# A change to a kernel

A Trainium2 kernel in raw Bass. Each change is traced through the code before it is run; then its result is given, and at the end why.

## The inputs

From the reference program:

~~~python
D_MODEL = 1024
BATCH = 1
SEQ = 512
DEPTH = 2
DEC_BATCH = 8
DEC_SEQ = 8
PAST_LEN = 2048
PAGE_SIZE = 128
N_MIXERS = 2
N_MLA_LAYERS = (DEPTH + 1) // 2
N_GLA_LAYERS = DEPTH // 2
D_FF = 2816
FFN_RESID = 0.5
EPS = 1e-6
MLA_HEADS = 8
MLA_Q_LORA = 384
MLA_KV_LORA = 256
MLA_NOPE = 128
MLA_ROPE = 64
MLA_V = 128
MLA_SCALE = (MLA_NOPE + MLA_ROPE) ** -0.5
ROPE_THETA = 10000.0
Q_BLOCK = 128
GLA_HEADS = 4
GLA_DK = D_MODEL // 2 // GLA_HEADS
GLA_DV = D_MODEL // GLA_HEADS
GLA_GATE_RANK = 16
GLA_GATE_NORM = 16.0
GLA_CHUNK = 64
kernel_name = 'hybrid_mla_gla_macaron_step'
_drawn_inputs = setup_inputs
def setup_inputs(seed: int = 0) -> dict:
    key = jax.random.key(seed)
    ks = jax.random.split(key, 24)
    n_pages = PAST_LEN // PAGE_SIZE
    n_pool = (DEC_BATCH * n_pages * 5) // 4
    def w(k, shape, fan_in):
        return jax.random.normal(k, shape, jnp.float32) * fan_in ** -0.5
    def gain(k, shape):
        return 1.0 + 0.02 * jax.random.normal(k, shape, jnp.float32)
    return {
        'x_prompt': jax.random.normal(ks[0], (BATCH, SEQ, D_MODEL), jnp.float32),
        'x_sample': jax.random.normal(ks[1], (DEC_BATCH, DEC_SEQ, D_MODEL), jnp.float32),
        'cache_ckv': jax.random.normal(ks[2], (N_MLA_LAYERS, n_pool, PAGE_SIZE, MLA_KV_LORA), jnp.float32),
        'cache_kpe': jax.random.normal(ks[3], (N_MLA_LAYERS, n_pool, PAGE_SIZE, MLA_ROPE), jnp.float32),
        'state_gla': 0.5 * jax.random.normal(ks[4], (N_GLA_LAYERS, DEC_BATCH, GLA_HEADS, GLA_DK, GLA_DV), jnp.float32),
        'page_table': jax.random.permutation(ks[5], n_pool)[:DEC_BATCH * n_pages].reshape(DEC_BATCH, n_pages).astype(jnp.int32),
        'norm_g': gain(ks[6], (DEPTH, 6, D_MODEL)),
        'ffn_w_in': w(ks[7], (DEPTH, 2, D_MODEL, 2 * D_FF), D_MODEL),
        'ffn_w_out': w(ks[8], (DEPTH, 2, D_FF, D_MODEL), D_FF),
        'mla_w_down': w(ks[9], (N_MLA_LAYERS, D_MODEL, MLA_Q_LORA + MLA_KV_LORA + MLA_ROPE), D_MODEL),
        'mla_g_q': gain(ks[10], (N_MLA_LAYERS, MLA_Q_LORA)),
        'mla_w_uq': w(ks[11], (N_MLA_LAYERS, MLA_Q_LORA, MLA_HEADS * (MLA_NOPE + MLA_ROPE)), MLA_Q_LORA),
        'mla_g_kv': gain(ks[12], (N_MLA_LAYERS, MLA_KV_LORA)),
        'mla_w_uk': w(ks[13], (N_MLA_LAYERS, MLA_KV_LORA, MLA_HEADS, MLA_NOPE), MLA_KV_LORA),
        'mla_w_uv': w(ks[14], (N_MLA_LAYERS, MLA_KV_LORA, MLA_HEADS, MLA_V), MLA_KV_LORA),
        'mla_w_o': w(ks[15], (N_MLA_LAYERS, MLA_HEADS * MLA_V, D_MODEL), MLA_HEADS * MLA_V),
        'gla_w_in': w(ks[16], (N_GLA_LAYERS, D_MODEL, 2 * GLA_HEADS * GLA_DK + 2 * GLA_HEADS * GLA_DV), D_MODEL),
        'gla_w_gk1': w(ks[17], (N_GLA_LAYERS, D_MODEL, GLA_GATE_RANK), D_MODEL),
        'gla_w_gk2': w(ks[18], (N_GLA_LAYERS, GLA_GATE_RANK, GLA_HEADS * GLA_DK), GLA_GATE_RANK),
        'gla_b_gk': 0.1 * jax.random.normal(ks[19], (N_GLA_LAYERS, GLA_HEADS * GLA_DK), jnp.float32),
        'gla_g_norm': gain(ks[20], (N_GLA_LAYERS, GLA_DV)),
        'gla_w_o': w(ks[21], (N_GLA_LAYERS, GLA_HEADS * GLA_DV, D_MODEL), GLA_HEADS * GLA_DV),
    }
def setup_inputs(seed=0):
    import zlib
    import numpy as np
    out = dict(_drawn_inputs(seed))
    spreads = {}
    factors = {'mla_g_q': 2.794, 'gla_g_norm': 5.458}
    for name, (base, spread) in spreads.items():
        noise = np.random.default_rng([zlib.crc32(name.encode()), seed]).standard_normal(out[name].shape)
        drawn = base * np.exp(spread * noise) if base else spread * noise
        out[name] = __import__('jax').numpy.asarray(drawn.astype(out[name].dtype))
    for name, factor in factors.items():
        out[name] = (out[name] * factor).astype(out[name].dtype)
    return out
~~~

## The kernel

This version passes the check below. Parts that the changes do not touch are left out, as marked.

~~~python
from contextlib import ExitStack
import numpy as np
import concourse.bass as bass
from concourse import mybir
F32 = mybir.dt.float32
F32R = mybir.dt.float32r
ALU = mybir.AluOpType
ACT = mybir.ActivationFunctionType
AX = mybir.AxisListType
P = 128
D_MODEL, SEQ, DEC_BATCH, DEC_SEQ = 1024, 512, 8, 8
D_FF = 2816
EPS = 1e-6
FFN_RESID = 0.5
DT = D_MODEL // P
FT = D_FF // P
TOK = SEQ + DEC_BATCH * DEC_SEQ
HALF = TOK // 2
SLOTS = 3
SLOT_W = 8 * P
OUT_SPLIT = (8, 7, 7)
RING = 6
HEADS, NOPE, ROPE, VD = 8, 128, 64, 128
Q_LORA, KV_LORA = 384, 256
QT, KT = Q_LORA // P, KV_LORA // P
N_POOL, PAGE, PAST = 160, 128, 2048
PAGES = PAST // PAGE
MLA_SCALE = (NOPE + ROPE) ** -0.5
NEW = DEC_BATCH * DEC_SEQ
QR = HEADS * DEC_SEQ
QB = SEQ // P
ATT = HEADS * QB
MLA_IN = QT + KT + 1
MLA_BLOCKS = MLA_IN + HEADS + 2 + 2 + DT
MLA_UNITS = 2 * MLA_IN + 4 + 4 * HEADS + HEADS + 2 * QB + KT + 2 * DT
LOOK = 4
S_BANK = (0, 1, 6, 7)
PAIRS = DEC_BATCH // 2
GROUPS = PAGES // 4
SP_PAGES = 2
KEYS = 4 * PAGE
GH, DK, DV = 4, 128, 256
GATE_RANK, GATE_NORM = 16, 16.0
GATE_ONE = 32
GLA_IN = 1 + 2 * GH + 2 * DT
TT = 5
GLA_BLOCKS = GLA_IN + DT
LEVELS = 7
GLA_UNITS = 2 * GLA_IN + 4 * TT + TT + GH * (LEVELS + 1 + 4) + 2 * GH + 2 * DT
GLA_STORES = 1
STAGES = ["ffn", "mla", "ffn", "ffn", "gla", "ffn"]
PRE_GAIN = [0, 2, 4, 6, 8, 10]
POST_GAIN = [1, 3, 5, 7, 9, 11]
def hybrid_step(nc, io, stages=STAGES):
    pre_gain = PRE_GAIN
    post_gain = [None] + POST_GAIN
    with ExitStack() as ctx:
        def sem(name):
            return ctx.enter_context(nc.semaphore(name))
        at = [(nc.sbuf_base + 63) // 64 * 64]
        def sb(name, shape, dt=F32, offset=None):
            if offset is None:
                offset = at[0]
                at[0] += (int(np.prod(shape[1:])) * 4 + 31) // 32 * 32
            return nc.alloc_sbuf_tensor_at(name, shape, dt, offset=offset)
        psum = ctx.enter_context(nc.psum_tensor("psum", [P, 8, 512], F32))
# ... lines 67 to 74 left out
        raw = [sb(f"raw{i}", [P, SLOT_W]) for i in range(SLOTS)]
        w_hi = [sb(f"w_hi{i}", [P, SLOT_W], F32R) for i in range(SLOTS)]
        w_lo = [sb(f"w_lo{i}", [P, SLOT_W], F32R) for i in range(SLOTS)]
# ... lines 78 to 86 left out
        ident = sb("ident", [P, P])
# ... lines 88 to 124 left out
        C_W = PAGES * (KV_LORA + ROPE) * 4
# ... lines 126 to 159 left out
        SS = 6
# ... lines 161 to 166 left out
        masked_s = sb("masked_s", [NEW, 2, NEW], offset=work_at + 8 * SEQ)
        zmin = sb("zmin", [P, TT, GH * DK], offset=g_at + 24 * W4)
        lmask = sb("lmask", [P, LEVELS + 1, P], offset=tail_at)
        tri = sb("tri", [P, P + NEW], offset=tail_at + (LEVELS + 1) * P * 4)
        gc_at = tail_at + (LEVELS + 1) * P * 4 + (P + NEW) * 4
        glast = sb("glast", [P, GH, QB + DEC_BATCH], offset=gc_at)
        g_norm = sb("g_norm", [P, DV // P + DEC_BATCH], offset=gc_at + 192)
        eps_v = sb("eps_v", [P, 1], offset=gc_at + 192 + 64)
        assert gc_at + 192 + 96 <= nc.sbuf_usable_end, (gc_at, nc.sbuf_usable_end)
        s_h_in, s_const, s_gain = sem("s_h_in"), sem("s_const"), sem("s_gain")
        s_raw = [sem(f"s_raw{i}") for i in range(SLOTS)]
        s_hi, s_lo = sem("s_hi"), sem("s_lo")
        s_used = sem("s_used")
        s_unit, s_evicted = sem("s_unit"), sem("s_evicted")
        s_silu, s_gu, s_guhi, s_gulo = sem("s_silu"), sem("s_gu"), sem("s_guhi"), sem("s_gulo")
        s_sq, s_acc = sem("s_sq"), sem("s_acc")
        s_stat, s_root = sem("s_stat"), sem("s_root")
        s_rst, s_rpre = sem("s_rst"), sem("s_rpre")
        s_yn, s_hnew = sem("s_yn"), sem("s_hnew")
        s_xhi, s_xlo = sem("s_xhi"), sem("s_xlo")
        s_hsq, s_hacc = sem("s_hsq"), sem("s_hacc")
        s_out = sem("s_out")
        s_mla_c, s_ukt, s_uvf = sem("s_mla_c"), sem("s_ukt"), sem("s_uvf")
# ... lines 190 to 215 left out
        H = [slice(0, HALF), slice(HALF, TOK)]
        FB, FO = 2 * FT, DT * len(OUT_SPLIT)
        n_st = len(stages)
# ... lines 219 to 225 left out
        def pair_unit(j, hf):
            return 2 * hf + j if j < 2 else 2 * j + hf
        M_SUM = 2 * MLA_IN
        M_Q = M_SUM + 4
        M_K = M_Q + 4 * HEADS
        M_V = M_K + HEADS
        M_L = M_V + 2 * QB
        M_O = M_L + KT
# ... lines 234 to 253 left out
        for kind, _, _ in g_plan:
            g_unit.append(u)
            u += 2 if kind == "in" else 1
        G_SUM = u
        G_O = G_SUM + 2 * GH
        assert G_O + 2 * DT == GLA_UNITS, (G_O + 2 * DT, GLA_UNITS)
        gla_used = [3, 4] + [u + 2 for (kind, _, _), u in zip(g_plan, g_unit) if kind == "in"]
        N_X = GH * LEVELS
# ... lines 262 to 265 left out
        def x_of(i):
            return i // LEVELS, i % LEVELS
        def halves(tile, lv):
            b = P >> (lv + 1)
            n = TOK if lv >= 4 else SEQ
            v = tile[:, 0:n].rearrange("p (j c) -> p j c", c=2 * b)
            return v[:, :, 0:b], v[:, :, b:2 * b], v[:, :, b - 1:b].to_broadcast([P, n // (2 * b), b])
        def rows_of(t):
            return P if t < QB else NEW
        def load_pages(eng, u0, landed, lo, hi):
            eng.wait_ge(s_table, 16)
            eng.wait_ge(s_o, HEADS)
            eng.wait_ge(s_evicted, u0 + M_O)
            eng.wait_ge(s_qpes, HEADS)
            for b in range(DEC_BATCH):
                if b >= SLOTS:
                    eng.wait_ge(s_pv, b - SLOTS + 1)
                for g in range(GROUPS):
                    with eng.Fori(lo, hi) as i:
                        page = eng.value_load(table[0:1, bass.ds(PAGES * b + 4 * g + i, 1)], min_val=0,
                                              max_val=N_POOL - 1)
                        eng.dma_start(cache[b % SLOTS][:, 4 * g + i, :],
                                      io["cache"][page]).then_inc(landed[b % SLOTS][g], 16)
        blk = ctx.enter_context(nc.Block())
        @blk.sync
        def _(sp):
            sp.dma_start(h[:, :, H[0]], io["x_t"][:, :, H[0]]).then_inc(s_h_in, 16)
            sp.dma_start(gains[:, :], io["gains"]).then_inc(s_const, 16)
            def load(n, src, slot, width):
                if not (isinstance(n, int) and n < SLOTS):
                    sp.wait_ge(s_lo, n - (SLOTS - 1))
                sp.dma_start(raw[slot][:, 0:width], src).then_inc(s_raw[slot], 16)
            def ffn(st):
                b0, f = first_block[st], ffn_no[st]
                w_in, w_out = io["ffn_in"], io["ffn_out"]
                for j in range(2):
                    load(b0 + j, w_in[f, j], (b0 + j) % SLOTS, SLOT_W)
                    if st == 0 and j == 0:
                        sp.dma_start(h[:, :, H[1]], io["x_t"][:, :, H[1]]).then_inc(s_h_in, 16)
                with sp.Fori(0, (FB - 2) // 6) as i:
                    for j in range(6):
                        load(b0 + 2 + 6 * i + j, w_in[f, 2 + 6 * i + j], (b0 + 2 + j) % SLOTS, SLOT_W)
                b1 = b0 + FB
                with sp.Fori(0, DT) as m:
                    k0 = 0
                    for c, nk in enumerate(OUT_SPLIT):
                        load(b1 + 3 * m + c, w_out[f, m, :, k0 * P:(k0 + nk) * P], (b1 + c) % SLOTS, nk * P)
                        k0 += nk
            def mla(st):
                n0, u0 = first_block[st], first_unit[st]
                srcs = [io["mla_down"][j] for j in range(MLA_IN)] + [io["mla_uq"][j] for j in range(HEADS)]
                srcs += [io["mla_uk"][j] for j in range(2)] + [io["mla_uv"][j] for j in range(2)]
                srcs += [io["mla_wo"][m] for m in range(DT)]
                def load_n(j):
                    load(n0 + j, srcs[j], (n0 + j) % SLOTS, srcs[j].shape[1])
                for j in range(MLA_IN):
                    load_n(j)
                sp.dma_start(rope_tab[:, :], io["rope_tab"]).then_inc(s_mla_c, 16)
                sp.dma_start(mask[:, :], io["mask"]).then_inc(s_mla_c, 16)
                sp.dma_start(mla_g[:, :], io["mla_g"]).then_inc(s_mla_c, 16)
                sp.dma_start(table[:, :], io["page_table"]).then_inc(s_table, 16)
                for j in range(MLA_IN, MLA_IN + HEADS):
                    load_n(j)
                sp.wait_ge(s_evicted, u0 + M_SUM + 4)
                sp.dma_start(uk_t[:, :, :], io["mla_uk_t"]).then_inc(s_ukt, 16)
                sp.wait_ge(s_ckv, KT)
                sp.dma_start(io["ckv_t"], ckv[:, :, :]).then_inc(s_out, 16)
                sp.wait_ge(s_kpe, 1)
                sp.dma_start(io["kpe_t"], kpe[:, :]).then_inc(s_out, 16)
                for j in range(MLA_IN + HEADS, MLA_IN + HEADS + 4 + SLOTS):
                    load_n(j)
                load_pages(sp, u0, s_cache, 0, SP_PAGES)
                sp.wait_ge(s_score, GROUPS * DEC_BATCH)
                sp.dma_start(uv_f[:, :, :], io["mla_uv_f"]).then_inc(s_uvf, 16)
                for j in range(MLA_BLOCKS - DT + SLOTS, MLA_BLOCKS):
                    load_n(j)
            def gla(st):
                n0 = first_block[st]
                sp.wait_ge(s_lo, n0)
                for dst, name in ((lmask, "lmask"), (tri, "tri"), (g_norm, "g_norm")):
                    sp.dma_start(dst[:, :] if name != "lmask" else dst[:, :, :], io[name]).then_inc(g_const, 16)
                def load_n(j):
                    src = io["gla_in"][j] if j < GLA_IN else io["gla_wo"][j - GLA_IN]
                    load(n0 + j, src, (n0 + j) % SLOTS, SLOT_W)
                for j in range(4):
                    load_n(j)
                sp.wait_ge(s_rpre, 2 * st + 2)
                sp.dma_start(gk2[:, :], io["gk2"]).then_inc(g_const, 16)
                for j in range(4, GLA_IN + SLOTS):
                    load_n(j)
                sp.wait_ge(g_att, GH * LEVELS)
                sp.wait_ge(g_att_s, 3 * GH)
                for b in range(SS):
                    sp.dma_start(st_s[b][:, :, :], io["state_gla"][b]).then_inc(g_load[b], 16)
                sp.wait_ge(g_se, GH * QB)
                sp.dma_start(io["state_p"], state[0][:, :, :]).then_inc(s_out, 16)
                for b in range(DEC_BATCH):
                    sp.wait_ge(g_sne, 2 * (b + 1))
                    sp.dma_start(io["state_s"][b], st_s[b % SS][:, :, :]).then_inc(g_store[b % SS], 16)
                    if b + SS < DEC_BATCH:
                        sp.wait_ge(g_store[b % SS], 16)
                        sp.dma_start(st_s[b % SS][:, :, :], io["state_gla"][b + SS]).then_inc(g_load[b % SS], 16)
                for i in range(SS):
                    sp.wait_ge(g_store[i], 32 if i + SS < DEC_BATCH else 16)
                for j in range(GLA_IN + SLOTS, GLA_BLOCKS):
                    load_n(j)
            sp.dma_start(ident[:, :], io["ident"]).then_inc(s_const, 16)
            for st, kind in enumerate(stages):
                {"ffn": ffn, "mla": mla, "gla": gla}[kind](st)
            sp.wait_ge(s_hnew, 2 * DT * n_st)
            sp.dma_start(io["y_t"], h[:, :, :]).then_inc(s_out, 16)
            sp.wait_ge(s_out, 16 * (1 + 2 * stages.count("mla") + GLA_STORES * stages.count("gla")))
        @blk.scalar
        def _(act):
            def split_hi(slot, landed, used=None):
                act.wait_ge(s_raw[slot], landed)
                if used is not None:
                    act.wait_ge(*used)
                act.activation(w_hi[slot][:, :], raw[slot][:, :], ACT.Copy).then_inc(s_hi, 1)
            def landed(n):
                return 16 * (n // SLOTS + 1)
            def root(count, dst, hf):
                act.wait_ge(s_stat, count)
                act.activation(dst, bank[6 + hf][:, 0:HALF], ACT.Sqrt, bias=eps_d[:, 0:1]).then_inc(s_root, 1)
            def chain(b, hf, ks=range(DT)):
                for k in ks:
                    c = 2 * DT * b + DT * hf + k
                    if b == 0:
                        act.wait_ge(s_h_in, 16 * (hf + 1))
                        act.wait_ge(s_gain, 2)
                    else:
                        act.wait_ge(s_hnew, c - 2 * DT + 1)
                    gk = pre_gain[b] * DT + k
                    act.activation(x_hi[:, k, H[hf]], h[:, k, H[hf]], ACT.Identity,
                                   scale=gain_s[:, gk:gk + 1]).then_inc(s_xhi, 1)
                    if c >= 2:
                        act.wait_ge(s_hacc, c - 1)
                    act.activation(sqp[:, c % 2, :], h[:, k, H[hf]], ACT.Square).then_inc(s_hsq, 1)
            def roots_pre(st):
                root(stat_pre[st] + 1, r_pre[:, H[0]], 0)
                root(stat_pre[st] + 2, r_pre[:, H[1]], 1)
            def silu(u, hf):
                act.wait_ge(s_evicted, u + 1)
                act.activation(work[:, hf, :], work[:, hf, :], ACT.Silu).then_inc(s_silu, 1)
            def gate_hi(n, i, hf):
                act.wait_ge(s_gu, n + 1)
                act.activation(gu_hi[:, i, H[hf]], work[:, 2 + hf, :], ACT.Copy).then_inc(s_guhi, 1)
            def square(y, m, hf, ev, acc_n=None):
                act.wait_ge(s_evicted, ev)
                if acc_n is not None:
                    act.wait_ge(s_acc, acc_n)
                act.activation(work[:, hf, :], y[:, m, H[hf]], ACT.Square).then_inc(s_sq, 1)
# ... lines 418 to 436 left out
                def split_out(m, c):
                    n = n0 + c + 2
                    used = (s_unit, v0 + 2 * m) if c == 0 else (s_used, 2 * DT * f + 2 * m + c)
                    split_hi(n % SLOTS, landed(n) + 16 * m, used)
# ... lines 441 to 460 left out
            def mix_out(st, n0, v0):
                with act.Fori(0, 2) as i:
                    for m in range(3):
                        n = n0 + m + 2
                        split_hi(n % SLOTS, landed(n) + 16 * i, (s_unit, v0 + 2 * m + 6 * i))
                        for hf in range(2):
                            square(y_mix, m + 3 * i, hf, v0 + 2 * m + hf + 1 + 6 * i)
                a0, b = 2 * DT * st, st + 1
                n = n0 + DT
                split_hi(n % SLOTS, landed(n), (s_unit, v0 + 12))
                square(y_mix, 6, 0, v0 + 13)
                square(y_mix, 7, 0, v0 + 14, a0 + 13)
                root(stat_post[b] + 1, work[:, 2, :], 0)
                chain(b, 0, range(0, 4))
                split_hi((n + 1) % SLOTS, landed(n + 1), (s_unit, v0 + 15))
                chain(b, 0, range(4, 8))
                square(y_mix, 6, 1, v0 + 15)
                square(y_mix, 7, 1, v0 + 16, a0 + 15)
                root(stat_post[b] + 2, work[:, 3, :], 1)
                split_hi((n + 2) % SLOTS, landed(n + 2), (s_unit, v0 + 16))
                chain(b, 1)
            def mla(st):
                n0, u0 = first_block[st], first_unit[st]
                def split_n(j):
                    split_hi((n0 + j) % SLOTS, landed(n0 + j), (s_unit, u0 + mla_used[j - 3]))
# ... lines 486 to 505 left out
                def out_hi(hd):
                    act.wait_ge(s_o, hd + 1)
                    act.activation(x_hi[:, hd, 0:SEQ], bank[4 + hd % 2], ACT.Copy).then_inc(s_ohi, 1)
# ... lines 509 to 533 left out
                def pages(x):
                    for j in (1, 2):
                        act.wait_ge(s_tr, 3 * x + j + 1)
                        if x >= 2 and j == 1:
                            act.wait_ge(s_score, x - 1)
                        r = P if j == 1 else ROPE
                        act.activation(c_t[x % 2][0:r, j, :], bank[4 + j][0:r, :], ACT.Copy).then_inc(s_cta, 1)
# ... lines 541 to 563 left out
                mix_out(st, n0 + MLA_BLOCKS - DT, u0 + M_O)
            def gla(st):
                n0, u0 = first_block[st], first_unit[st]
                def split_n(j):
                    split_hi((n0 + j) % SLOTS, landed(n0 + j), (s_unit, u0 + gla_used[j - 3]))
                def level_exp(i):
                    if i < N_X:
                        hd, lv = x_of(i)
                        n = TOK if lv >= 4 else SEQ
                        act.wait_ge(g_dif, 2 * (i + 1))
                        act.activation(xl[i % 3][:, 0:n], xl[i % 3][:, 0:n], ACT.Exp).then_inc(g_exp, 1)
# ... lines 575 to 619 left out
                        u = u0 + G_SUM + 2 * hd + hf
                        act.wait_ge(s_unit, u + 1)
                        act.activation(o_r[:, hd, H[hf]], bank[u % RING][:, 0:HALF], ACT.Sqrt,
                                       bias=eps_v[:, 0:1]).then_inc(g_root, 1)
                for m in range(DT):
                    act.wait_ge(g_og, m + 1)
                    act.activation(x_hi[:, m, :], o_t[:, m, :], ACT.Copy).then_inc(g_ohi, 1)
                mix_out(st, n0 + GLA_IN, u0 + G_O)
            split_hi(0, 16)
            split_hi(1, 16)
            chain(0, 0)
            split_hi(2, 16)
            chain(0, 1)
            for st, kind in enumerate(stages):
                {"ffn": ffn, "mla": mla, "gla": gla}[kind](st)
        @blk.gpsimd
        def _(pool):
            def split_lo(slot, n1):
                pool.wait_ge(s_hi, n1)
                pool.tensor_tensor(w_lo[slot][:, :], raw[slot][:, :], w_hi[slot][:, :].bitcast(F32),
                                   ALU.subtract).then_inc(s_lo, 1)
            def low(n):
                split_lo(n % SLOTS, n + 1)
            def hacc(b, hf, ks=range(DT)):
                for k in ks:
                    c = 2 * DT * b + DT * hf + k
                    pool.wait_ge(s_hsq, c + 1)
                    if k == 0:
                        if b > 0:
                            pool.wait_ge(s_rst, 2 * (b - 1) + hf + 1)
                        pool.tensor_copy(acc[:, H[hf]], sqp[:, c % 2, :]).then_inc(s_hacc, 1)
                    else:
                        pool.wait_ge(s_hacc, c)
                        pool.tensor_tensor(acc[:, H[hf]], acc[:, H[hf]], sqp[:, c % 2, :], ALU.add).then_inc(s_hacc, 1)
            def ffn(st):
                b0 = first_block[st]
# ... lines 656 to 673 left out
            def mix_out(st, n0):
                with pool.Fori(0, 2) as i:
                    for m in range(3):
                        split_lo((n0 + m + 2) % SLOTS, n0 + m + 3 + 3 * i)
                low(n0 + DT)
                hacc(st + 1, 0, range(0, 4))
                low(n0 + DT + 1)
                hacc(st + 1, 0, range(4, 8))
                low(n0 + DT + 2)
                hacc(st + 1, 1)
            def mla(st):
                n0 = first_block[st]
                for j in range(3, MLA_BLOCKS - DT + 2):
                    low(n0 + j)
                load_pages(pool, first_unit[st], s_cache_p, SP_PAGES, 4)
                mix_out(st, n0 + MLA_BLOCKS - DT)
            def gla(st):
                n0 = first_block[st]
                def k_mul(i):
                    if i < N_X:
                        hd, lv = x_of(i)
                        pool.wait_ge(g_exp, i + 1)
                        first = halves(xl[i % 3], lv)[0]
                        pool.tensor_tensor(first, first, halves(qk[:, GH + hd, :], lv)[0], ALU.mult).then_inc(g_xk, 1)
                low(n0 + 3)
                xi = n_a = n_s = 0
                for (kind, a, c), u in zip(g_plan, g_unit):
# ... lines 701 to 705 left out
                    if kind == "lev":
# ... lines 707 to 709 left out
                        if c > 0:
                            pool.wait_ge(s_evicted, first_unit[st] + u + 1)
                            if c > 1:
                                pool.wait_ge(g_att, n_a)
                            pool.tensor_tensor(att_p[:, a, :], att_p[:, a, :], masked[:, n_a % 2, :], ALU.add).then_inc(g_att, 1)
                            n_a += 1
                    if kind == "levs" and c > 4:
                        pool.wait_ge(s_evicted, first_unit[st] + u + 1)
                        if c > 5:
                            pool.wait_ge(g_att_s, n_s)
                        pool.tensor_tensor(att_s[:, a, :], att_s[:, a, :], masked_s[:, n_s % 2, :], ALU.add).then_inc(g_att_s, 1)
                        n_s += 1
                pool.wait_ge(s_evicted, first_unit[st] + G_SUM)
                for hd in range(GH):
                    for b in range(DEC_BATCH):
                        last = pool.tensor_scalar(k_own[:, hd, b, :], kd_t[0:NEW, QB, hd * DK:(hd + 1) * DK],
                                                  g_norm[0:NEW, DV // P + b:DV // P + b + 1], None, ALU.mult)
                    last.then_inc(g_own, 1)
                mix_out(st, n0 + GLA_IN)
            low(0)
            low(1)
            hacc(0, 0)
            low(2)
            hacc(0, 1)
            for st, kind in enumerate(stages):
                {"ffn": ffn, "mla": mla, "gla": gla}[kind](st)
        @blk.vector
        def _(dve):
            dve.memset(ones[:, :], 1.0)
            dve.memset(eps_d[:, :], EPS * D_MODEL)
            dve.memset(eps_q[:, :], EPS * Q_LORA)
            dve.memset(eps_kv[:, :], EPS * KV_LORA)
            dve.memset(one_c[:, :], 1.0)
            dve.wait_ge(s_const, 32)
            dve.tensor_scalar(gain_s[:, :], gains[:, :], float(D_MODEL) ** 0.5, None, ALU.mult).then_inc(s_gain, 1)
            dve.wait_ge(s_gain, 1)
            for r in (1, 5, 7, 11):
                sl = slice(r * DT, (r + 1) * DT)
                last = dve.tensor_scalar(gain_s[:, sl], gain_s[:, sl], FFN_RESID, None, ALU.mult)
            last.then_inc(s_gain, 1)
            def x_low(b, hf, k):
                dve.wait_ge(s_xhi, 2 * DT * b + DT * hf + k + 1)
                gk = pre_gain[b] * DT + k
                dve.scalar_tensor_tensor(out=x_lo[:, k, H[hf]], in0=h[:, k, H[hf]], scalar=gain_s[:, gk:gk + 1],
                                         in1=x_hi[:, k, H[hf]].bitcast(F32), op0=ALU.mult,
                                         op1=ALU.subtract).then_inc(s_xlo, 1)
            def post(b, hf, y):
                rst = work[:, 2 + hf, :]
# ... lines 758 to 760 left out
                for k in range(DT + 2):
# ... lines 762 to 765 left out
                    if 1 <= k <= DT:
                        dve.wait_ge(s_yn, 2 * DT * (b - 1) + DT * hf + k)
                        dve.tensor_tensor(h[:, k - 1, H[hf]], h[:, k - 1, H[hf]], y[:, k - 1, H[hf]],
                                          ALU.add).then_inc(s_hnew, 1)
                    if k >= 2 and b < n_st:
                        x_low(b, hf, k - 2)
            def evict(u, dst, hf, bk, r=P):
                dve.wait_ge(s_unit, u + 1)
                dve.tensor_tensor(dst, bank[bk][0:r, 0:HALF], r_pre[0:r, H[hf]], ALU.mult).then_inc(s_evicted, 1)
            def r_ready(b, hf):
                dve.wait_ge(s_root, stat_pre[b] + hf + 1)
                dve.reciprocal(r_pre[:, H[hf]], r_pre[:, H[hf]]).then_inc(s_rpre, 1)
                dve.wait_ge(s_rpre, 2 * b + hf + 1)
            def out_unit(st, y, m, hf, u, bk, sq_n, acc_n):
                dve.wait_ge(s_unit, u + 1)
                dve.tensor_copy(y[:, m, H[hf]], bank[bk][:, 0:HALF]).then_inc(s_evicted, 1)
                dve.wait_ge(s_sq, sq_n)
                if acc_n is None:
                    dve.tensor_copy(acc[:, H[hf]], work[:, hf, :]).then_inc(s_acc, 1)
                else:
                    dve.wait_ge(s_acc, acc_n)
                    dve.tensor_tensor(acc[:, H[hf]], acc[:, H[hf]], work[:, hf, :], ALU.add).then_inc(s_acc, 1)
            def gate_up(q, hf, ev):
                dve.wait_ge(s_silu, q + 1)
                dve.wait_ge(s_evicted, ev)
                dve.tensor_tensor(work[:, 2 + hf, :], work[:, hf, :], work[:, 2 + hf, :], ALU.mult).then_inc(s_gu, 1)
            def gate_low(q, hf, pi):
                dve.wait_ge(s_guhi, q + 1)
                dve.tensor_tensor(gu_lo[:, pi, H[hf]], work[:, 2 + hf, :], gu_hi[:, pi, H[hf]].bitcast(F32),
                                  ALU.subtract).then_inc(s_gulo, 1)
            def ffn(st):
                u0, f = first_unit[st], ffn_no[st]
# ... lines 798 to 830 left out
            def mix_out(st, v0):
                a0 = 2 * DT * st
                for hf in range(2):
                    out_unit(st, y_mix, 0, hf, v0 + hf, (v0 + hf) % RING, a0 + hf + 1, None)
                for m in range(1, 6):
                    for hf in range(2):
                        n = 2 * m + hf
                        out_unit(st, y_mix, m, hf, v0 + n, (v0 + n) % RING, a0 + n + 1, a0 + n - 1)
                for hf in range(2):
                    for j in range(2):
                        n = 12 + 2 * hf + j
                        before = a0 + n if j else a0 + 11 + hf
                        out_unit(st, y_mix, 6 + j, hf, v0 + n, (v0 + n) % RING, a0 + n + 1, before)
                    post(st + 1, hf, y_mix)
            def mla(st):
                u0 = first_unit[st]
                for hf in range(2):
                    r_ready(st, hf)
                    for j in range(2):
                        u = u0 + pair_unit(j, hf)
                        evict(u, down[:, j, H[hf]], hf, u % RING)
                for j in range(2, MLA_IN):
                    for hf in range(2):
                        u = u0 + pair_unit(j, hf)
                        evict(u, down[:, j, H[hf]], hf, u % RING)
                dve.wait_ge(s_mla_c, 48)
                dve.wait_ge(s_evicted, u0 + 2 * MLA_IN)
                t_k = [work[0:ROPE, 2 * i:2 * i + 2, :].rearrange("p a b -> p (a b)") for i in range(2)]
                dve.tensor_tensor(t_k[0], down[0:ROPE, MLA_IN - 1, :], rope_tab[0:ROPE, :], ALU.mult).then_inc(s_rt, 1)
                dve.tensor_tensor(t_k[1], down[ROPE:P, MLA_IN - 1, :], rope_tab[ROPE:P, :], ALU.mult).then_inc(s_rt, 1)
                dve.tensor_scalar(mla_g[:, 0:QT], mla_g[:, 0:QT], float(Q_LORA) ** 0.5, None, ALU.mult).then_inc(s_mg, 1)
                dve.tensor_scalar(mla_g[:, QT:], mla_g[:, QT:], float(KV_LORA) ** 0.5, None, ALU.mult).then_inc(s_mg, 1)
                dve.wait_ge(s_rt, 2)
                dve.tensor_tensor(kpe[:, :], t_k[0], t_k[1], ALU.add).then_inc(s_kpe, 1)
                for j in range(2):
# ... lines 866 to 877 left out
                for j in range(QT):
                    dve.wait_ge(s_cqhi, j + 1)
                    dve.tensor_tensor(cq_lo[:, j, :], down[:, j, :], cq_hi[:, j, :].bitcast(F32),
                                      ALU.subtract).then_inc(s_cqlo, 1)
                for j in range(KT):
                    dve.wait_ge(s_kvhi, j + 1)
                    dve.tensor_tensor(kv_lo[:, j, :], ckv[:, j, :], kv_hi[:, j, :].bitcast(F32),
                                      ALU.subtract).then_inc(s_kvlo, 1)
                r = 0
                for hd in range(HEADS):
# ... lines 888 to 927 left out
                def out_low(hd):
                    dve.wait_ge(s_ohi, hd + 1)
                    dve.tensor_tensor(x_lo[:, hd, 0:SEQ], bank[4 + hd % 2], x_hi[:, hd, 0:SEQ].bitcast(F32),
                                      ALU.subtract).then_inc(s_olo, 1)
                for w in range(ATT + 1):
                    if w < ATT:
# ... lines 934 to 954 left out
                def pages(x):
                    dve.wait_ge(s_tr, 3 * x + 1)
                    if x >= 2:
                        dve.wait_ge(s_score, x - 1)
                    dve.tensor_copy(c_t[x % 2][:, 0, :], bank[4]).then_inc(s_ctv, 1)
# ... lines 960 to 1008 left out
            def gla(st):
# ... lines 1010 to 1027 left out
                def level_dif(i):
                    if i < N_X:
                        hd, lv = x_of(i)
                        x1, x2, _ = halves(xl[i % 3], lv)
                        g1, g2, ref = halves(cum[:, hd, :], lv)
                        if i >= 3:
                            dve.wait_ge(s_unit, u0 + lev_unit[i - 3] + 1)
                        dve.tensor_tensor(x1, ref, g1, ALU.subtract).then_inc(g_dif, 1)
                        dve.tensor_tensor(x2, g2, ref, ALU.subtract).then_inc(g_dif, 1)
                def q_mul(i):
                    if i < N_X:
                        hd, lv = x_of(i)
                        dve.wait_ge(g_exp, i + 1)
                        second = halves(xl[i % 3], lv)[1]
                        dve.tensor_tensor(second, second, halves(qk[:, hd, :], lv)[1], ALU.mult).then_inc(g_xq, 1)
# ... lines 1043 to 1051 left out
                for (kind, a, c), un in zip(g_plan, g_unit):
# ... lines 1053 to 1068 left out
                    if kind == "gate" and a == TT - 1:
                        for t in range(TT):
# ... lines 1071 to 1073 left out
                            dve.tensor_tensor(gate[0:r, t, :], zmin[0:r, t, :], gate[0:r, t, :],
                                              ALU.subtract).then_inc(g_gate, 1)
                    if kind == "cum":
                        if a < GH:
# ... lines 1078 to 1081 left out
                    if kind == "in" and a == 9:
                        dve.wait_ge(s_evicted, u)
                        for hd in range(GH):
                            dve.wait_ge(g_eg, TT + hd + 1)
                            dve.tensor_tensor(qg[:, hd, :], qg[:, hd, :], qk[:, hd, :], ALU.mult).then_inc(g_qg, 1)
                            for lo, hi, n in ((0, SEQ, P), (SEQ, TOK, DEC_SEQ)):
                                g = cum[:, hd, lo:hi].rearrange("p (c t) -> p c t", t=n)
                                d = kd[:, hd, lo:hi].rearrange("p (c t) -> p c t", t=n)
                                ref = g[:, :, n - 1:n].to_broadcast([P, (hi - lo) // n, n])
                                dve.tensor_tensor(d, ref, g, ALU.subtract).then_inc(g_kdif, 1)
                        for hd in range(GH):
                            dve.wait_ge(g_kexp, hd + 1)
# ... lines 1094 to 1168 left out
                    dve.wait_ge(g_silu, m + 1)
                    dve.tensor_tensor(o_t[:, m, :], o_t[:, m, :], og[:, m, :], ALU.mult).then_inc(g_og, 1)
                for m in range(DT):
                    dve.wait_ge(g_ohi, m + 1)
                    dve.tensor_tensor(x_lo[:, m, :], o_t[:, m, :], x_hi[:, m, :].bitcast(F32),
                                      ALU.subtract).then_inc(g_olo, 1)
                for i in range(SS):
                    dve.wait_ge(g_store[i], 32 if i + SS < DEC_BATCH else 16)
                mix_out(st, u0 + G_O)
            for hf in range(2):
                for k in range(DT):
                    x_low(0, hf, k)
            for st, kind in enumerate(stages):
                {"ffn": ffn, "mla": mla, "gla": gla}[kind](st)
        @blk.tensor
        def _(pe):
            def three(out, w, x, start, stop):
                (wh, wl), (xh, xl) = w, x
                pe.matmul(out, wh, xh, start=start, stop=False)
                pe.matmul(out, wh, xl, start=False, stop=False)
                return pe.matmul(out, wl, xh, start=False, stop=stop)
            def weights(slot, c0, n=P):
                return w_hi[slot][:, c0:c0 + n], w_lo[slot][:, c0:c0 + n]
            def free(u):
                if not (isinstance(u, int) and u < RING):
                    pe.wait_ge(s_evicted, u - (RING - 1))
            def free_soon(u):
                pe.wait_ge(s_evicted, u - (RING - 3))
            def x_unit(bk, slot, hf, wait_x=None):
                for k in range(DT):
                    if wait_x is not None:
                        pe.wait_ge(s_xlo, wait_x + k + 1)
                    last = three(bank[bk][:, 0:HALF], weights(slot, k * P), (x_hi[:, k, H[hf]], x_lo[:, k, H[hf]]),
                                 k == 0, k == DT - 1)
                return last
            def stat(hf):
                pe.matmul(bank[6 + hf][:, 0:HALF], ones[:, :], acc[:, H[hf]], start=True, stop=True).then_inc(s_stat, 1)
            def in_pair(st):
                b0, u0 = first_block[st], first_unit[st]
                for hf in range(2):
                    for j in range(2):
                        u = u0 + 2 * hf + j
                        if hf == 0:
                            pe.wait_ge(s_lo, b0 + j + 1)
                        free(u)
                        last = x_unit(u % RING, (b0 + j) % SLOTS, hf, 2 * DT * st + DT * hf if j == 0 else None)
                        last.then_inc(s_unit, 1)
                    pe.wait_ge(s_hacc, 2 * DT * st + DT * (hf + 1))
                    stat(hf)
            def ffn(st):
                b0, u0, f = first_block[st], first_unit[st], ffn_no[st]
                in_pair(st)
                with pe.Fori(0, (FT - 1) // 3) as i:
                    for p in range(1, 4):
                        for g in range(2):
                            n = b0 + 2 * p + g
                            pe.wait_ge(s_lo, n + 1 + 6 * i)
                            for hf in range(2):
                                u = u0 + 4 * p + 2 * g + hf
# ... lines 1228 to 1231 left out
                def out_part(c, hf, slot, bk):
                    k0 = sum(OUT_SPLIT[:c])
                    for k in range(OUT_SPLIT[c]):
                        last = three(bank[bk][:, 0:HALF], weights(slot, k * P),
                                     (gu_hi[:, k0 + k, H[hf]], gu_lo[:, k0 + k, H[hf]]),
                                     c == 0 and k == 0, c == len(OUT_SPLIT) - 1 and k == OUT_SPLIT[c] - 1)
                    return last
                def out_tile(m, more):
                    for c in range(3):
                        n = n0 + 3 * m + c
                        pe.wait_ge(s_lo, n + 1 + 3 * more)
                        for hf in range(2):
                            u = v0 + 2 * m + hf
# ... lines 1245 to 1256 left out
                for hf in range(2):
                    free(v1 + hf)
                    for c in range(3):
                        if hf == 0:
                            pe.wait_ge(s_lo, n1 + c + 1)
                        last = out_part(c, hf, (n1 + c) % SLOTS, (v1 + hf) % RING)
                        if hf == 1:
# ... lines 1264 to 1273 left out
            def mix_out(st, n0, v0):
                for m in range(6):
                    pe.wait_ge(s_lo, n0 + m + 1)
                    for hf in range(2):
                        u = v0 + 2 * m + hf
                        free(u)
                        x_unit(u % RING, (n0 + m) % SLOTS, hf).then_inc(s_unit, 1)
                for hf in range(2):
                    for j in range(2):
                        u = v0 + 12 + 2 * hf + j
                        if hf == 0:
                            pe.wait_ge(s_lo, n0 + 6 + j + 1)
                        free(u)
                        x_unit(u % RING, (n0 + 6 + j) % SLOTS, hf).then_inc(s_unit, 1)
                        if hf == 1 and j == 0:
                            pe.wait_ge(s_acc, 2 * DT * st + 14)
                            pe.wait_ge(s_rpre, 2 * st + 2)
                            stat(0)
                pe.wait_ge(s_acc, 2 * DT * st + 16)
                stat(1)
            def mla(st):
                n0, u0 = first_block[st], first_unit[st]
                in_pair(st)
                for j in range(2, MLA_IN):
                    pe.wait_ge(s_lo, n0 + j + 1)
                    for hf in range(2):
                        u = u0 + pair_unit(j, hf)
                        free(u)
                        x_unit(u % RING, (n0 + j) % SLOTS, hf).then_inc(s_unit, 1)
                for lo, hi in ((0, QT), (QT, QT + KT)):
                    pe.wait_ge(s_dsq, hi)
                    for hf in range(2):
                        u = u0 + M_SUM + 2 * (lo > 0) + hf
# ... lines 1307 to 1352 left out
                def scores(w):
                    hd, i = w // QB, w % QB
                    n = (i + 1) * P
                    out = bank[S_BANK[w % LOOK]][:, 0:n]
                    if w >= LOOK:
                        pe.wait_ge(s_exp, w - LOOK + 1)
                    pe.matmul(out, qn[:, hd, i * P:n], kn[:, hd, 0:n], start=True, stop=False)
                    pe.matmul(out, qpe[:, hd, i * P:n], kpe[:, 0:n], start=False, stop=True).then_inc(s_s, 1)
                def head_out(hd):
                    pe.wait_ge(s_pt, QB * (hd + 1))
                    if hd >= 2:
                        pe.wait_ge(s_olo, hd - 1)
                    for kt in range(QB):
                        last = pe.matmul(bank[4 + hd % 2][:, kt * P:SEQ], vp[:, kt, hd * VD:(hd + 1) * VD],
                                         pt[hd % 2][:, kt, kt * P:SEQ], start=kt == 0, stop=kt == QB - 1)
                    last.then_inc(s_o, 1)
# ... lines 1369 to 1400 left out
                def group_scores(x):
                    b, g = x // GROUPS, x % GROUPS
                    e = slice(QR * (b % 2), QR * (b % 2) + QR)
                    pe.wait_ge(s_ctv, x + 1)
                    pe.wait_ge(s_cta, 2 * (x + 1))
                    if b >= 2:
                        pe.wait_ge(s_exps, (GROUPS + 1) * (b // 2))
                    out = psum[e, g, :]
                    for rt in range(KT):
                        pe.matmul(out, q_lat[:, rt, b, :], c_t[x % 2][:, rt, :], start=rt == 0, stop=False)
                    pe.matmul(out, q_pes[:, b, :], c_t[x % 2][0:ROPE, 2, :], start=False, stop=True).then_inc(s_score, 1)
                def new_scores(b):
                    e = slice(QR * (b % 2), QR * (b % 2) + QR)
                    new = slice(SEQ + DEC_SEQ * b, SEQ + DEC_SEQ * (b + 1))
                    if b >= 2:
                        pe.wait_ge(s_ole, b // 2)
                    for rt in range(KT):
                        pe.matmul(psum[e, 7, 0:DEC_SEQ], q_lat[:, rt, b, :], ckv[:, rt, new], start=rt == 0, stop=False)
                    pe.matmul(psum[e, 7, 0:DEC_SEQ], q_pes[:, b, :], kpe[:, new], start=False,
                              stop=True).then_inc(s_snew, 1)
# ... lines 1421 to 1592 left out
def rotary_tables():
    half = ROPE // 2
    inv = (10000.0 ** (-np.arange(half) / half)).astype(np.float32)
    pos = np.concatenate([np.arange(SEQ), np.tile(PAST + np.arange(DEC_SEQ), DEC_BATCH)]).astype(np.float32)
    ang = inv[:, None] * pos[None, :]
    cos, sin = np.cos(ang), np.sin(ang)
    return np.concatenate([cos, cos, -sin, sin]).astype(np.float32)
def causal_masks():
    q, k = np.arange(P)[:, None], np.arange(P)[None, :]
    t, j = np.arange(P)[:, None] % DEC_SEQ, np.arange(DEC_SEQ)[None, :]
    return np.concatenate([np.where(k <= q, 0.0, -1e30), np.where(j <= t, 0.0, -1e30)], 1).astype(np.float32)
def lay_out(a):
    def tiles(w, cols):
        k, n = w.shape
        return w.reshape(k // P, P, n // cols, cols).transpose(2, 1, 0, 3)
    def flat(t):
        return np.ascontiguousarray(t.reshape(t.shape[0], P, -1))
# ... lines 1610 to 1661 left out
OUTPUTS = {"state_p": (P, GH, DV), "state_s": (DEC_BATCH, P, GH, DV), "y_t": (P, DT, TOK), "ckv_t": (P, KT, TOK), "kpe_t": (ROPE, TOK)}
def kernel(**inputs):
# ... lines 1664 to 1667 left out
    io = {k: nc.dram_tensor(k, v.shape, mybir.dt.from_np(v.dtype), kind="ExternalInput").ap() for k, v in arrays.items()}
    for name, shape in OUTPUTS.items():
        io[name] = nc.dram_tensor(name, shape, F32, kind="ExternalOutput").ap()
    hybrid_step(nc, io)
    got = _run(nc, [arrays], core_ids=[0]).results[0]
    def by_token(t):
        return t.transpose(1, 0, 2).reshape(-1, TOK).T
# ... lines 1675 to 1686 left out
~~~

## The check

Each version is built for the chip and then run in the instruction-level simulator with its race detector on. The run must end, and the outputs must be finite and agree with the reference within bounds. A version can fail by a data race, a semaphore race, a deadlock, NaN or inf, wrong values, a read of memory that it has not written, or a refusal by the build. The simulator fills memory that was never written with NaN and refuses most reads of bytes that still belong to an earlier tile.

## Change 1, to the kernel above

~~~diff
--- before.py
+++ after.py
@@ -34,6 +34,7 @@
 MLA_BLOCKS = MLA_IN + HEADS + 2 + 2 + DT
 MLA_UNITS = 2 * MLA_IN + 4 + 4 * HEADS + HEADS + 2 * QB + KT + 2 * DT
 LOOK = 4
+IN_PIECES = ((0, 2), (2, 4), (4, 8))
 S_BANK = (0, 1, 6, 7)
 PAIRS = DEC_BATCH // 2
 GROUPS = PAGES // 4
@@ -173,7 +174,8 @@
         g_norm = sb("g_norm", [P, DV // P + DEC_BATCH], offset=gc_at + 192)
         eps_v = sb("eps_v", [P, 1], offset=gc_at + 192 + 64)
         assert gc_at + 192 + 96 <= nc.sbuf_usable_end, (gc_at, nc.sbuf_usable_end)
-        s_h_in, s_const, s_gain = sem("s_h_in"), sem("s_const"), sem("s_gain")
+        s_h_in = [[sem(f"s_h_in{hf}_{i}") for i in range(len(IN_PIECES))] for hf in range(2)]
+        s_const, s_gain = sem("s_const"), sem("s_gain")
         s_raw = [sem(f"s_raw{i}") for i in range(SLOTS)]
         s_hi, s_lo = sem("s_hi"), sem("s_lo")
         s_used = sem("s_used")
@@ -289,7 +291,9 @@
         blk = ctx.enter_context(nc.Block())
         @blk.sync
         def _(sp):
-            sp.dma_start(h[:, :, H[0]], io["x_t"][:, :, H[0]]).then_inc(s_h_in, 16)
+            def load_x(hf, i):
+                lo, hi = IN_PIECES[i]
+                sp.dma_start(h[:, lo:hi, H[hf]], io["x_t"][:, lo:hi, H[hf]]).then_inc(s_h_in[hf][i], 16)
             sp.dma_start(gains[:, :], io["gains"]).then_inc(s_const, 16)
             def load(n, src, slot, width):
                 if not (isinstance(n, int) and n < SLOTS):
@@ -301,7 +305,11 @@
                 for j in range(2):
                     load(b0 + j, w_in[f, j], (b0 + j) % SLOTS, SLOT_W)
                     if st == 0 and j == 0:
-                        sp.dma_start(h[:, :, H[1]], io["x_t"][:, :, H[1]]).then_inc(s_h_in, 16)
+                        for i in range(len(IN_PIECES)):
+                            load_x(0, i)
+                    if st == 0 and j == 1:
+                        for i in range(len(IN_PIECES)):
+                            load_x(1, i)
                 with sp.Fori(0, (FB - 2) // 6) as i:
                     for j in range(6):
                         load(b0 + 2 + 6 * i + j, w_in[f, 2 + 6 * i + j], (b0 + 2 + j) % SLOTS, SLOT_W)
@@ -320,6 +328,7 @@
                     load(n0 + j, srcs[j], (n0 + j) % SLOTS, srcs[j].shape[1])
                 for j in range(MLA_IN):
                     load_n(j)
+                sp.dma_start(ident[:, :], io["ident"]).then_inc(s_mla_c, 16)
                 sp.dma_start(rope_tab[:, :], io["rope_tab"]).then_inc(s_mla_c, 16)
                 sp.dma_start(mask[:, :], io["mask"]).then_inc(s_mla_c, 16)
                 sp.dma_start(mla_g[:, :], io["mla_g"]).then_inc(s_mla_c, 16)
@@ -369,12 +378,12 @@
                     sp.wait_ge(g_store[i], 32 if i + SS < DEC_BATCH else 16)
                 for j in range(GLA_IN + SLOTS, GLA_BLOCKS):
                     load_n(j)
-            sp.dma_start(ident[:, :], io["ident"]).then_inc(s_const, 16)
             for st, kind in enumerate(stages):
                 {"ffn": ffn, "mla": mla, "gla": gla}[kind](st)
-            sp.wait_ge(s_hnew, 2 * DT * n_st)
-            sp.dma_start(io["y_t"], h[:, :, :]).then_inc(s_out, 16)
-            sp.wait_ge(s_out, 16 * (1 + 2 * stages.count("mla") + GLA_STORES * stages.count("gla")))
+            for hf, lo, hi in ((0, 0, 8), (1, 0, 4), (1, 4, 7), (1, 7, 8)):
+                sp.wait_ge(s_hnew, 2 * DT * (n_st - 1) + DT * hf + hi)
+                sp.dma_start(io["y_t"][:, lo:hi, H[hf]], h[:, lo:hi, H[hf]]).then_inc(s_out, 16)
+            sp.wait_ge(s_out, 16 * (4 + 2 * stages.count("mla") + GLA_STORES * stages.count("gla")))
         @blk.scalar
         def _(act):
             def split_hi(slot, landed, used=None):
@@ -391,7 +400,9 @@
                 for k in ks:
                     c = 2 * DT * b + DT * hf + k
                     if b == 0:
-                        act.wait_ge(s_h_in, 16 * (hf + 1))
+                        for i, (lo, hi) in enumerate(IN_PIECES):
+                            if k == lo:
+                                act.wait_ge(s_h_in[hf][i], 16)
                         act.wait_ge(s_gain, 2)
                     else:
                         act.wait_ge(s_hnew, c - 2 * DT + 1)
@@ -626,8 +637,9 @@
                     act.activation(x_hi[:, m, :], o_t[:, m, :], ACT.Copy).then_inc(g_ohi, 1)
                 mix_out(st, n0 + GLA_IN, u0 + G_O)
             split_hi(0, 16)
+            chain(0, 0, range(0, 4))
             split_hi(1, 16)
-            chain(0, 0)
+            chain(0, 0, range(4, 8))
             split_hi(2, 16)
             chain(0, 1)
             for st, kind in enumerate(stages):
@@ -726,9 +738,10 @@
                                                   g_norm[0:NEW, DV // P + b:DV // P + b + 1], None, ALU.mult)
                     last.then_inc(g_own, 1)
                 mix_out(st, n0 + GLA_IN)
-            low(0)
+            hacc(0, 0, range(0, 4))
+            pool.wait_ge(s_lo, 1)
             low(1)
-            hacc(0, 0)
+            hacc(0, 0, range(4, 8))
             low(2)
             hacc(0, 1)
             for st, kind in enumerate(stages):
@@ -740,7 +753,7 @@
             dve.memset(eps_q[:, :], EPS * Q_LORA)
             dve.memset(eps_kv[:, :], EPS * KV_LORA)
             dve.memset(one_c[:, :], 1.0)
-            dve.wait_ge(s_const, 32)
+            dve.wait_ge(s_const, 16)
             dve.tensor_scalar(gain_s[:, :], gains[:, :], float(D_MODEL) ** 0.5, None, ALU.mult).then_inc(s_gain, 1)
             dve.wait_ge(s_gain, 1)
             for r in (1, 5, 7, 11):
@@ -853,7 +866,7 @@
                     for hf in range(2):
                         u = u0 + pair_unit(j, hf)
                         evict(u, down[:, j, H[hf]], hf, u % RING)
-                dve.wait_ge(s_mla_c, 48)
+                dve.wait_ge(s_mla_c, 64)
                 dve.wait_ge(s_evicted, u0 + 2 * MLA_IN)
                 t_k = [work[0:ROPE, 2 * i:2 * i + 2, :].rearrange("p a b -> p (a b)") for i in range(2)]
                 dve.tensor_tensor(t_k[0], down[0:ROPE, MLA_IN - 1, :], rope_tab[0:ROPE, :], ALU.mult).then_inc(s_rt, 1)
@@ -1175,6 +1188,8 @@
                 for i in range(SS):
                     dve.wait_ge(g_store[i], 32 if i + SS < DEC_BATCH else 16)
                 mix_out(st, u0 + G_O)
+            dve.wait_ge(s_hi, 1)
+            dve.tensor_tensor(w_lo[0][:, :], raw[0][:, :], w_hi[0][:, :].bitcast(F32), ALU.subtract).then_inc(s_lo, 1)
             for hf in range(2):
                 for k in range(DT):
                     x_low(0, hf, k)
~~~

### Trace

1. Hunks in order.
 - `IN_PIECES = ((0, 2), (2, 4), (4, 8))` is added.
 - `s_h_in` becomes a 2 by 3 list of semaphores; `s_const` and `s_gain` are kept.
 - sync: `load_x(hf, i)` replaces the two half loads of `h`; three pieces go out after block 0's load and three after block 1's.
 - sync, mla: `ident` is loaded on `s_mla_c`; its start-up load on `s_const` is removed.
 - sync, end: `y_t` leaves in four DMAs, with `s_hnew` waits and a new `s_out` total.
 - scalar: `chain` waits per piece; start-up runs chunks 0-3, then `split_hi(1)`, then chunks 4-7.
 - gpsimd: `low(0)` goes; `hacc` 0-3 comes first, then a wait `s_lo >= 1`, then `low(1)`.
 - vector: `s_const` wait 32 to 16; `s_mla_c` wait 48 to 64; a subtract into `w_lo[0]` with an `s_lo` increment.

2. Input pieces. Pieces (0,2), (2,4), (4,8) cover chunks 0 to 7 once. Each DMA has its own semaphore, so 16 means that whole piece has landed; this is the Trainium skill's "DMA: Bandwidth & Descriptors" rule of one semaphore per in-flight transfer. In `chain` with b = 0, k = 0 waits on piece 0, k = 2 on piece 1, k = 4 on piece 2; k = 1, 3, 5 to 7 follow those waits on the same scalar queue. With `range(4, 8)`, k = 4 still equals a `lo`. For hf = 1 the full range meets all three. The vector reader of `h`, `x_low`, waits `s_xhi`, raised by an activation that follows the piece wait. Every printed read of `h` at b = 0 is covered.

3. Sync order at the start. `gains`, block 0, three pieces of half 0, block 1, three pieces of half 1. `load` for n = 0, 1 has no wait, since both are ints below 3. In the `Fori`, n = 2 waits `s_lo >= 0` and n = 3 waits `s_lo >= 1`. No start-up transfer waits on compute, so every piece is issued.

4. Could the new interleaving of scalar, gpsimd and vector lock up? Scalar: `split_hi(0)` needs `s_raw[0]` only and gives `s_hi` = 1. Chunk 0 needs its piece and `s_gain` 2; vector raises that after `s_const` 16, before its new subtract. Squares: c = 2 waits `s_hacc` 1, c = 3 waits 2. Gpsimd performs `hacc` 0-3 first, so these are met. Scalar then does `split_hi(1)`, giving `s_hi` = 2. Vector's subtract waits `s_hi` 1 and gives `s_lo` = 1. Gpsimd passes `s_lo >= 1`, and `low(1)` passes `s_hi >= 2`, giving `s_lo` = 2. Chunk 4 waits `s_hacc` 3 and chunk 5 waits 4, both already supplied. Chunk 6 waits 5, which comes after `low(1)`, whose needs are met. Chunk 7 waits 6. Then `split_hi(2)`, `low(2)` and the second half follow the old order. Tensor's first unit needs `s_lo` 1 and `s_xlo` 1 to 8, all reached. No cycle exists.

5. Two engines now raise `s_lo`. Is that a semaphore race? Vector raises it once, from 0 to 1. Gpsimd's first increment is in `low(1)`, behind its own `pool.wait_ge(s_lo, 1)`. So value 1 always means block 0 and value 2 always adds block 1; later increments are gpsimd's in block order. Tensor's `pe.wait_ge(s_lo, b0 + j + 1)` and sync's n = 3 wait can each be met in one way only. The order is explicit.

6. Memory of the moved subtract. It reads `raw[0]` and `w_hi[0]` after `s_hi` 1, which follows both the landing and the copy. Reload of `raw[0]` as block 3 waits `s_lo >= 1`, raised by that subtract. The next write of `w_lo[0]`, for block 3, waits `s_hi` 4, and gpsimd has already waited on `s_lo` 1, so write-after-write is ordered; the block-3 `split_hi` in ffn is partly left out, but its line is unchanged. Operands are full 128-partition SBUF tensors starting in one quadrant, legal for VectorE; the same subtract form with an F32 bitcast input is used in `gate_low`. Shared-port contention with gpsimd costs time only.

7. Vector neighbours. The subtract sits after the gain scaling and before `x_low`. It consumes nothing from the preceding vector instructions, and `x_low` waits on `s_xhi`, hence behind `s_gain` 2 for `gain_s`. This is safe without leaning on the vector pipeline drain.

8. `s_const`. Only `gains` raises it now, by 16, and `dve.wait_ge(s_const, 16)` is the full count. A left-out wait for 32 elsewhere would hang, but none is printed.

9. `ident` arriving late: who reads it first? Its writes are now in mla, with four DMAs on `s_mla_c` (`ident`, `rope_tab`, `mask`, `mla_g`), 64 in total; vector waits exactly 64, so no partial count can pass. The transposes that would use it are left out. Printed lines show that `kpe`, needed by `scores`, is produced by vector after that wait, and `load_pages` waits on `s_o`, downstream of the scores. Probability and page transposes are therefore behind 64. Stage 0 is ffn, and its printed parts never name `ident`; gla comes after mla. `ident` has its own allocation with no offset given, so its load displaces nothing printed. `stages` holds one mla, so 64 is met once. Any other wait for 48 in left-out lines cannot be judged here.

10. Output pieces. n_st = 6, so the base is 80. Waits are 80+0+8 = 88, 80+8+4 = 92, 95 and 96. `post` raises `s_hnew` per chunk, hf 0 then hf 1, and `chain` uses the same numbering (`c - 2 * DT + 1`). VectorE's queue is strict FIFO, so 92 means chunks 0-3 of half 1 are final. The DMA reads of `h` and the continuing vector writes touch disjoint chunks or halves. The four `y_t` regions cover everything once: half 0 all 8 chunks; half 1 0-4, 4-7, 7-8. For b = 6, `b < n_st` is false, so `x_low` adds no reader.

11. Final count. Raisers of `s_out`: `ckv_t`, `kpe_t`, `state_p` and four `y_t`, 7 in total, 112. The wait is 16 * (4 + 2 + 1) = 112. Concurrent DMAs share this semaphore, but only the full total is awaited. `state_s` uses `g_store`, unchanged.

12. Resources. Five extra semaphores; the total cannot be formed because several declarations are left out. No SBUF or PSUM is added.

13. Weighing. The riskiest access is the late `ident` load: closed by `dve.wait_ge(s_mla_c, 64)` ahead of everything the printed transpose inputs depend on. The shared `s_lo` is closed by `pool.wait_ge(s_lo, 1)`. No fault stands in the printed lines; the remaining risk is an unseen wait or `ident` reader. The forecast is that the version passes.

Verdict before the run: it passes the check (chance of passing: 88 in 100).

### Result

The version passed the check. It also gave the right result on a Trainium2 chip.

## Why change 1 passed

A near version deadlocked:

~~~text
DeadlockException: Deadlock detected!
simulate(): machine quiescent with 58 timeline(s) still parked — deadlock:
  core 0 I-1919: parked on SemWait { wait: SyncWait { sync_type: semaphore, id: 131, ant_name: Some("s_hacc"), wait_mode: sem_ge_imm, wait_value: Some(1), wait_reg: None }, receive_overhead_ns: 8 }
  core 0 I-19416: parked on SemWait { wait: SyncWait { sync_type: semaphore, id: 112, ant_name: Some("s_lo"), wait_mode: sem_ge_reg, wait_value: None, wait_reg: Some("SP_tmp_173") }, receive_overhead_ns: 0 }
[cut]
~~~

From that version to this one:

~~~diff
--- before.py
+++ after.py
@@ -739,7 +739,8 @@
                     last.then_inc(g_own, 1)
                 mix_out(st, n0 + GLA_IN)
+            hacc(0, 0, range(0, 4))
             pool.wait_ge(s_lo, 1)
             low(1)
-            hacc(0, 0)
+            hacc(0, 0, range(4, 8))
             low(2)
             hacc(0, 1)
~~~

The weak point is the start-up order on two queues. Scalar now runs `split_hi(0, 16)`, then `chain(0, 0, range(0, 4))`, then `split_hi(1, 16)`. In `chain`, `act.wait_ge(s_hacc, c - 1)` starts at c = 2, so chunk 2 needs `s_hacc` 1 and chunk 3 needs 2 before scalar can reach `split_hi(1, 16)`. Gpsimd supplies these first, through `hacc(0, 0, range(0, 4))`. Only then does it enter `low(1)`, which waits `s_hi` 2, raised by `split_hi(1, 16)`.

The near version ran `low(1)` ahead of the whole `hacc(0, 0)`. Gpsimd waits for `s_hi` 2 and scalar waits for `s_hacc` 1, each behind the other. The message shows I-1919 parked on `s_hacc` with value 1, which is likely scalar's chunk 2. The parked register wait on `s_lo` (I-19416) is likely a later block load in sync's `load`, a consequence: vector's subtract raises `s_lo` to 1, and the next increment is inside `low(1)`.

The deciding rule, that an engine's stream stops at an unmet wait, shows in the message and fits the Trainium skill's account of separate instruction streams synchronised by semaphores.

The trace in hindsight. The forecast was right. Step 4 decided it: it puts `hacc` 0-3 ahead of `low(1)` and counts the `s_hacc` and `s_hi` values that the near version fails to supply in time. Step 13 ranks the late `ident` load as the riskiest access; the near run shows a break in the start-up order instead, which step 4 had closed for this version. Step 9 rests partly on left-out lines, for the transposes that read `ident`; steps 8 and 9 also leave open unseen waits for 32 on `s_const` or 48 on `s_mla_c`, and step 12 an unformed semaphore total. The pass settles those for the check, and the right result on the chip agrees.

To carry over. When a producer's start-up work is split so that one part moves ahead of another step on its queue, follow each small-buffer wait in that part to the consumer's queue, and check that the consumer does not first wait for the step that was overtaken.
